# A change to a kernel

A Trainium2 kernel in raw Bass. Each change is traced through the code before it is run; then its result is given, and at the end why.

## The inputs

From the reference program:

~~~python
D_MODEL = 1024
BATCH = 1
SEQ = 2048
DEPTH = 1
DEC_BATCH = 8
DEC_SEQ = 8
PAST_LEN = 4096
PAGE_SIZE = 128
HD = 64
N_ATT_HEADS = D_MODEL // 128
ATT_WIDTH = N_ATT_HEADS * HD
MLSTM_HEADS = 4
MLSTM_WIDTH = D_MODEL - ATT_WIDTH
MLSTM_HD = MLSTM_WIDTH // MLSTM_HEADS
ROT_DIM = HD // 4
ROPE_THETA = 500000.0
DILATED = ((128, 1), (512, 4), (2048, 16))
MAX_WINDOW = 2048
BLOCK = 128
CONV_W = 4
CHUNK = 128
D_FF = 4 * D_MODEL
EPS = 1e-6
IN_SIZES = (ATT_WIDTH, ATT_WIDTH, ATT_WIDTH, 2 * MLSTM_WIDTH, MLSTM_WIDTH, MLSTM_WIDTH, 2 * MLSTM_HEADS)
IN_COLS = sum(IN_SIZES)
IN_SPLITS = tuple(int(s) for s in np.cumsum(IN_SIZES)[:-1])
kernel_name = 'dilated_swa_mlstm_hybrid_step'
_drawn_inputs = setup_inputs
def setup_inputs(seed: int = 0) -> dict:
    key = jax.random.key(seed)
    ks = jax.random.split(key, 20)
    nrm = jax.random.normal
    wb = min(MAX_WINDOW, PAST_LEN)
    f_bias = jnp.linspace(3.0, 6.0, MLSTM_HEADS, dtype=jnp.float32)[None, :] + 0.1 * nrm(ks[9], (DEPTH, MLSTM_HEADS))
    i_bias = 0.1 * nrm(ks[10], (DEPTH, MLSTM_HEADS))
    return {
        'x_prompt': nrm(ks[0], (BATCH, SEQ, D_MODEL), jnp.float32),
        'x_sample': nrm(ks[1], (DEC_BATCH, DEC_SEQ, D_MODEL), jnp.float32),
        'cache_win_k': nrm(ks[2], (DEPTH, DEC_BATCH, wb, N_ATT_HEADS, HD), jnp.float32),
        'cache_win_v': nrm(ks[3], (DEPTH, DEC_BATCH, wb, N_ATT_HEADS, HD), jnp.float32),
        'state_conv': nrm(ks[4], (DEPTH, DEC_BATCH, CONV_W - 1, 2 * MLSTM_WIDTH), jnp.float32),
        'state_C': 0.2 * nrm(ks[5], (DEPTH, DEC_BATCH, MLSTM_HEADS, MLSTM_HD, MLSTM_HD), jnp.float32),
        'state_n': 0.2 * nrm(ks[6], (DEPTH, DEC_BATCH, MLSTM_HEADS, MLSTM_HD), jnp.float32),
        'state_m': jax.random.uniform(ks[7], (DEPTH, DEC_BATCH, MLSTM_HEADS), jnp.float32, 0.0, 4.0),
        'norm1_g': 1.0 + 0.01 * nrm(ks[8], (DEPTH, D_MODEL)),
        'w_in': nrm(ks[11], (DEPTH, D_MODEL, IN_COLS)) * D_MODEL ** -0.5,
        'b_gate': jnp.concatenate([i_bias, f_bias], axis=-1),
        'w_conv': nrm(ks[12], (DEPTH, CONV_W, 2 * MLSTM_WIDTH)) * CONV_W ** -0.5,
        'b_conv': 0.01 * nrm(ks[13], (DEPTH, 2 * MLSTM_WIDTH)),
        'mh_norm_g': 1.0 + 0.01 * nrm(ks[14], (DEPTH, MLSTM_WIDTH)),
        'w_out': nrm(ks[15], (DEPTH, D_MODEL, D_MODEL)) * D_MODEL ** -0.5,
        'norm2_g': 1.0 + 0.01 * nrm(ks[16], (DEPTH, D_MODEL)),
        'w_up': nrm(ks[17], (DEPTH, D_MODEL, D_FF)) * D_MODEL ** -0.5,
        'w_down': nrm(ks[18], (DEPTH, D_FF, D_MODEL)) * D_FF ** -0.5,
        'norm_f_g': 1.0 + 0.01 * nrm(ks[19], (D_MODEL,)),
    }
def setup_inputs(seed=0):
    import zlib
    import numpy as np
    out = dict(_drawn_inputs(seed))
    spreads = {}
    factors = {'norm1_g': 2.942,
     'mh_norm_g': 45.689,
     'norm2_g': 32.355,
     'norm_f_g': 32.677,
     'b_conv': 8.0}
    for name, (base, spread) in spreads.items():
        noise = np.random.default_rng([zlib.crc32(name.encode()), seed]).standard_normal(out[name].shape)
        drawn = base * np.exp(spread * noise) if base else spread * noise
        out[name] = __import__('jax').numpy.asarray(drawn.astype(out[name].dtype))
    for name, factor in factors.items():
        out[name] = (out[name] * factor).astype(out[name].dtype)
    return out
~~~

## The kernel

This version passes the check below. Parts that the changes do not touch are left out, as marked.

~~~python
import numpy as np
import concourse.bass as bass
from concourse import mybir
from contextlib import ExitStack
F32 = mybir.dt.float32
F32R = mybir.dt.float32r
BF16 = mybir.dt.bfloat16
ALU = mybir.AluOpType
ACT = mybir.ActivationFunctionType
AX = mybir.AxisListType
P = 128
D = 1024
KC = D // P
SEQ = 2048
DEC_B, DEC_T = 8, 8
NS = DEC_B * DEC_T
NT = SEQ + NS
TILES = SEQ // P + 1
ROWS = TILES * P
H, HD = 8, 64
AW = H * HD
ROT = HD // 4
MH, MD = 4, 128
MW = MH * MD
# ... lines 25 to 27 left out
NEG = -1.0e30
NCH = SEQ // P
QK, KK, VK, OB, VB = range(5)
CONVW = 4
FRONT = 3 * KC * 512 + 2 * D + 2 * (4 + 8 * P) + 2 * (8 * P + NS)
SHARED_AT = FRONT
REC_AT = SHARED_AT + 2184
# ... lines 35 to 38 left out
class Chain:
    def __init__(self, eng, sem):
        self.eng, self.sem, self.n, self.moved = eng, sem, 0, 0
    def mark(self, ins):
        ins.then_inc(self.sem, 1)
        self.n += 1
# ... lines 45 to 51 left out
class _ChainLoop:
    def __init__(self, chain, trips, per):
        self.chain, self.trips, self.per = chain, trips, per
# ... lines 55 to 66 left out
class Norm:
    def __init__(self, nc, sem, tag, rows_of, xb, xn, small, gain, hi, lo, tr, ident):
        self.nc, self.rows_of, self.xb, self.xn, self.small, self.gain = nc, rows_of, xb, xn, small, gain
        self.hi, self.lo, self.tr, self.ident = hi, lo, tr, ident
        self.x_in = [sem(f"{tag}_x_in{s}") for s in range(2)]
        self.ssq, self.var, self.root, self.xn_ready, self.turned, self.hi_ready, self.lo_ready = (
            sem(f"{tag}_{n}") for n in ("ssq", "var", "root", "xn", "turned", "hi", "lo"))
    def load(self, sp, T, s, first):
        if not first:
            sp.wait_ge(self.xn_ready, T - 1)
        sp.dma_start(self.xb[:, s], self.rows_of(T)).then_inc(self.x_in[s], 16)
# ... lines 78 to 128 left out
    def sync_group(self, sp, n, between=None):
# ... lines 130 to 164 left out
    def pe_group(self, pe, n, after=None):
# ... lines 166 to 177 left out
        ins = nc.tensor.matmul(out, al, bh, start=False, stop=(k == n - 1))
# ... lines 179 to 188 left out
        ins = nc.tensor.matmul(out, a, bl, start=False, stop=(k == n - 1))
# ... lines 190 to 192 left out
def project(K):
    nc, sem = K.nc, K.sem
# ... lines 195 to 199 left out
    with ExitStack() as ctx:
        def sb(name, shape, dt=F32):
            return ctx.enter_context(nc.sbuf_tensor("p1_" + name, shape, dt))
        hT_hi = sb("hT_hi", [P, KC, 9 * P], F32R)
        hT_lo = sb("hT_lo", [P, KC, 9 * P], F32R)
        def front(name, at, shape, dt=F32):
            return K.place("p1_" + name, at, shape, dt)
# ... lines 207 to 217 left out
        small = sb("small", [P, 2, 8])
# ... lines 219 to 250 left out
        norm = Norm(nc, sem, "p1", lambda T: xv[T], xb, xn, small, gain, hT_hi, hT_lo,
# ... lines 252 to 267 left out
        def _(sp):
            def load_first():
                sp.dma_start(first_raw[:].rearrange("p k c -> p (k c)"), K.w_qk[0]).then_inc(wq_in, 16)
            def constants():
                sp.dma_start(gain[:], K.norm1_g.partition_broadcast(P)).then_inc(gain_in, 16)
# ... lines 273 to 277 left out
            def load_tile(x):
                n, src = x // 2, K.win[KK] if x % 2 else K.proj[QK]
                rows = src[P * n:P * (n + 1)]
                if x % 2:
                    rows = rows.rearrange("(e u) c -> u e c", u=16)
                sp.dma_start(staged[:, x], rows).then_inc(staged_in, 16)
# ... lines 284 to 725 left out
class GateTables:
# ... lines 727 to 730 left out
    def __init__(self, K, sb, bank):
        self.K, self.bank = K, bank
        R = self.R
        self.t = {n: sb("gt_" + n, [R, P]) for n in ("ig", "fg", "mag", "soft", "lf", "b", "u", "U", "g", "ng", "mt",
                                                     "w_in", "e_mt", "w_T", "ones")}
        col = sb("gt_col", [R, 8])
        self.MP, self.NGT, self.WTI, self.MN = (col[:, k:k + 1] for k in range(4))
        self.ends = sb("gt_ends", [MH, 2, NCH])
        self.msc = sb("gt_msc", [MH, NCH + 1])
        names = ("own", "pad", "gates_in", "ends_out", "ends_in", "m_out", "m_in", "ng_out",
                 "tabs_out", "fin", "act_step", "wti_in")
        self.s = {n: K.sem("gt_" + n) for n in names}
        self.ends_dram = K.dram("gate_ends", (2, self.RP))
        self.mprev_dram = K.dram("gate_mprev", (self.RP,))
        self.tab_dram = K.dram("gate_tab", (4, self.RS, DEC_T))
        self.wti_dram = K.dram("gate_wti", (R,))
# ... lines 747 to 756 left out
        K, s, t = self.K, self.s, self.t
# ... lines 758 to 763 left out
        K, nc, s, t = self.K, self.K.nc, self.s, self.t
# ... lines 765 to 771 left out
    def sync_m(self, sp):
        K, nc, s = self.K, self.K.nc, self.s
        RP = self.RP
        with nc.allow_non_contiguous_dma(reason="a few words"):
            sp.wait_ge(s["own"], self.M_DONE)
            sp.dma_start(self.mprev_dram.rearrange("(c h) -> h c", h=MH), self.msc[:, 0:NCH]).then_inc(s["m_out"], 16)
            sp.wait_ge(s["m_out"], 16)
            sp.dma_start(self.MP[0:RP, :], self.mprev_dram.rearrange("(r a) -> r a", a=1)).then_inc(s["m_in"], 16)
            sp.dma_start(K.o["m_prompt"].rearrange("a b (h c) -> (a b h) c", c=1), self.msc[:, NCH:NCH + 1]).then_inc(s["fin"], 16)
    def sync_weights(self, sp):
        K, nc, s, t = self.K, self.K.nc, self.s, self.t
        RP = self.RP
        with nc.allow_non_contiguous_dma(reason="a few words"):
# ... lines 785 to 790 left out
            sp.dma_start(K.wti[:], self.wti_dram.partition_broadcast(P)).then_inc(s["wti_in"], 16)
    def sync_sample(self, sp):
        K, nc, s, t = self.K, self.K.nc, self.s, self.t
        RP, R = self.RP, self.R
        with nc.allow_non_contiguous_dma(reason="a few words"):
            sp.dma_start(K.ng_sample, t["ng"][RP:R, 0:DEC_T]).then_inc(s["fin"], 16)
# ... lines 797 to 811 left out
        own = self.own = Chain(act, s["act_step"])
# ... lines 813 to 816 left out
        A, s, t, own = self.K.nc.scalar.activation, self.s, self.t, self.own
# ... lines 818 to 822 left out
        own.mark(A(self.WTI, self.MP, ACT.Exp, bias=self.NGT))
# ... lines 824 to 839 left out
    def dve_gates(self, dve):
# ... lines 841 to 844 left out
        chain.mark(v.tensor_scalar(t["ng"][:], t["g"][:], -1.0, None, ALU.mult))
        chain.link(v.tensor_tensor(t["mt"][:], t["b"][:], t["g"][:], ALU.add))
        chain.link(v.tensor_copy(self.NGT, t["ng"][:, P - 1:P]))
        assert chain.n == self.G_DONE
        chain.link(v.tensor_copy(self.MN, t["mt"][:, P - 1:P]))
        assert chain.n == self.LAST
    def dve_tables(self, dve, taken):
        K, s, RP = self.K, self.s, self.RP
# ... lines 853 to 860 left out
class Slots:
    BANKS = 4
    FIRST = 3
    def __init__(self):
        self.sets = []
        for n in range(NCH):
            for a in range(3):
                blocks = 1 if a == 2 or (n if a == 0 else n % 4) == 0 else 2
                for y in range(blocks):
                    self.sets.append((n, a, y, blocks, y == blocks - 1))
        self.count = len(self.sets)
        span = self.count - self.FIRST
        self.at = {}
        for q in range(4 * NCH):
            self.at.setdefault(self.FIRST + q * span // (4 * NCH), []).append(("S", "x", "in", "c")[q % 4] + str(q // 4))
        self.slot_of = {piece: g for g, pieces in self.at.items() for piece in pieces}
        order = []
        for g in range(self.count + 1):
            for piece in self.at.get(g, ()):
                order += self.groups(piece)
            if g:
                order += self.values(g - 1)
            if g < self.count:
                order += [("pt", g, 0), ("pt", g, 1)]
        self.place = {group: k for k, group in enumerate(order)}
        self.taken, counts = {}, {"a": 0, "d": 0}
        for group in order:
            by = "a" if group[0] == "x" or (group[0] == "pt" and (group[2] == 0 or self.busy(group[1]))) else "d"
            counts[by] += 1
            self.taken[group] = (by, counts[by])
        self.order = order
# ... lines 892 to 920 left out
def mix_prompt(K):
    nc, sem = K.nc, K.sem
    HW = HD + 2
    HV = HD + 1
    VW = MD + 1
    T = Slots()
    with ExitStack() as ctx:
        def sb(name, shape, dt=F32):
            return ctx.enter_context(nc.sbuf_tensor("mx_" + name, shape, dt))
        C = K.C
        staged = K.place("mx_staged", 0, [P, 2 * NCH, AW])
        later = [12 * AW]
        def front(name, *shape):
# ... lines 934 to 943 stand in the diff
        mk = sb("mk", [P, 5, P])
        top = sb("top", [P, 2, H])
        maskT = sb("maskT", [P, P])
        mq = sb("mq", [P, 2, MH, P])
        mkk = sb("mkk", [P, 2, MH, P])
# ... lines 949 to 955 stand in the diff
        hh, sq, hg, gs = front("hh", MH, MD), front("sq", MH, MD), front("hg", MH, MD), front("gs", MW)
        hb = front("hb", 2, MH, MD)
        sm = sb("sm", [P, 10, MH])
        sc = [ctx.enter_context(nc.psum_tensor(f"mx_sc{i}", [P, 2, 512], F32)) for i in range(2)]
        rot = [ctx.enter_context(nc.psum_tensor(f"mx_rot{i}", [P, 512], F32)) for i in range(4)]
        opening = [sc[0][:, 0], sc[0][:, 1], sc[1][:, 0], sc[1][:, 1]] + [r[:] for r in rot]
        s = {n: sem("mx_" + n) for n in (
            "staged_turned", "q_out", "k_out", "mk_in", "fills", "masked",
            "scores", "maxes", "exps", "made", "taken_a", "taken_d", "gain_in",
            "arg", "wm", "recip", "hh", "sq", "ms", "rms", "scale", "hg", "gs", "hb", "own", "pool_own", "next_in")}
        taken = {"a": s["taken_a"], "d": s["taken_d"]}
        v_in = [sem(f"mx_v_in{a}") for a in range(3)]
        q_ready = [sem(f"mx_q_ready{a}") for a in range(3)]
# ... lines 969 to 976 stand in the diff
        def queries(t, a, n):
            if a == 0:
                return t[P * n:P * (n + 1)]
            if a == 1:
                return t[0:SEQ].rearrange("(b p r) c -> r b p c", p=P, r=4)[n // 4, n % 4]
            return t[0:SEQ].rearrange("(p r) c -> r p c", r=16)[n]
        def keys(t, a, n):
            if a == 0:
                return [(slice(0, P), t[P * n:P * (n + 1)].rearrange("(e u) c -> u e c", u=16))]
            if a == 1:
                i, j = n // 4, n % 4
                return [(slice(32 * x, 32 * (x + 1)),
                         t[512 * j + P * x:512 * j + P * (x + 1)].rearrange("(e w r) c -> r w e c", w=4, r=4)[i]) for x in range(4)]
            return [(slice(0, P), t[0:SEQ].rearrange("(p r) c -> r p c", r=16)[n])]
# ... lines 991 to 1007 left out
        def _(sp):
            def load_v(a, n):
                for r, src in keys(K.win[VK], a, n):
                    sp.dma_start(v_raw[a][r], src).then_inc(v_in[a], 16)
            def load_ml(m):
                p, t = m % 2, slice(m * P, (m + 1) * P)
                sp.dma_start(mq[:, p], qkt[0:MH, :, t].rearrange("h p t -> p h t")).then_inc(qkv_in[p], 16)
                sp.dma_start(mkk[:, p], qkt[MH:2 * MH, :, t].rearrange("h p t -> p h t")).then_inc(qkv_in[p], 16)
                sp.dma_start(vx[:, p, :, 0:MD], K.proj[VB, t, :].rearrange("p (h d) -> p h d", h=MH)).then_inc(qkv_in[p], 16)
                sp.dma_start(ob[:, p], K.proj[OB, t, :]).then_inc(qkv_in[p], 16)
            def load_gb(m):
                p = m % 2
                sp.dma_start(gb[:, p], K.ng_rows[MH * m:MH * (m + 1), :].partition_broadcast(P)).then_inc(gb_in[p], 16)
# ... lines 1021 to 1028 left out
            sp.dma_start(mhg[:], K.ins["mh_norm_g"].partition_broadcast(P)).then_inc(s["gain_in"], 16)
            for a in range(3):
                for n in range(LEAD[a]):
                    sp.wait_ge(v_ready[a], n + 1)
                    load_v(a, n + 1)
            for g in range(T.count + 6):
                for m in T.pieces(g - 1, "c"):
                    if m + 2 < NCH:
# ... lines 1037 to 1039 left out
                        load_gb(m + 2)
                if 2 <= g < T.count + 2 and T.sets[g - 2][4]:
                    n, a = T.sets[g - 2][0:2]
                    after(sp, T.taken[T.values(g - 2)[-1]])
                    sp.dma_start(queries(K.parts[a], a, n), part[a][:, n % 2].rearrange("p h c -> p (h c)")).then_inc(part_out[a][n % 2], 16)
# ... lines 1045 to 1050 stand in the diff
                    load_sample_rows(K, sp, s["next_in"])
                for m in T.pieces(g - 5, "in"):
                    sp.wait_ge(s["hb"], m + 1)
# ... lines 1054 to 1064 stand in the diff
            own = Chain(pool, s["pool_own"])
            own.mark(g_.memset(maskT[:], 0.0))
            for a in range(3):
                own.mark(g_.memset(vh[a][:, :, :, HD:HV], 1.0))
            own.wait()
            own.link(g_.affine_select(out=maskT[:], in_=maskT[:], compare_op=ALU.is_ge, fill=NEG, base=0,
                                      pattern=[[1, P]], channel_multiplier=-1))
            def values_in(a, n):
# ... lines 1073 to 1075 left out
                g_.tensor_copy(vh[a][:, n % 2, :, 0:HD], v_raw[a][:].rearrange("p (h d) -> p h d", h=H)).then_inc(v_ready[a], 1)
            def arguments(m):
# ... lines 1078 to 1080 left out
                g_.tensor_tensor(arg[:], gb[:, p], maskT[:].rearrange("p (a t) -> p a t", a=1).broadcast_to([P, MH, P]),
                                 ALU.add).then_inc(s["arg"], 1)
# ... lines 1083 to 1093 left out
            pool.wait_ge(s["q_out"], NCH)
# ... lines 1095 to 1098 left out
            for g in range(T.count + 6):
                for m in T.pieces(g - 1, "in"):
# ... lines 1101 to 1106 left out
                    g_.tensor_tensor(gs[:], ob[:, m % 2], mhg[:], ALU.mult).then_inc(s["gs"], 1)
# ... lines 1108 to 1112 left out
                if 2 <= g < T.count + 2 and T.sets[g - 2][4]:
                    n, a = T.sets[g - 2][0:2]
                    if n + LEAD[a] < NCH:
                        values_in(a, n + LEAD[a])
                if g < T.count and T.sets[g][1] and T.sets[g][2] == 0 and T.sets[g][0] + 1 < NCH:
                    queries_in(T.sets[g][1], T.sets[g][0] + 1)
                for m in T.pieces(g - 2, "S"):
                    if m + 1 < NCH:
                        arguments(m + 1)
                for m in T.pieces(g - 4, "in"):
                    pool.wait_ge(s["hg"], m + 1)
                    pool.wait_ge(s["scale"], m + 1)
                    if m >= 2:
                        pool.wait_ge(hb_out[m % 2], 16 * (m // 2))
                    g_.tensor_tensor(hb[:, m % 2], hg[:], bc(sm[:, 8]), ALU.mult).then_inc(s["hb"], 1)
        @block.scalar
        def _(act):
            A = nc.scalar.activation
            nc.scalar.preload_act_table_set(LN_EXP)
            for n in range(NCH):
# ... lines 1133 to 1144 left out
            def weights(m):
                act.wait_ge(s["arg"], m + 1)
                if m:
                    after(act, T.taken["S", m - 1, 0])
                for h in range(MH):
                    ins = A(wm[:, h], arg[:, h], ACT.Exp, bias=K.tab_p[:, 0, MH * m + h:MH * m + h + 1])
                ins.then_inc(s["wm"], 1)
            act.wait_ge(s["k_out"], NCH)
# ... lines 1153 to 1181 left out
        def _(dve):
            v = nc.vector
            chain = Chain(dve, s["own"])
            v.memset(vx[:, :, :, MD:VW], 1.0).then_inc(s["fills"], 1)
# ... lines 1186 to 1196 left out
            def maxes(g):
                n, a, y, blocks, _ = T.sets[g]
                if y == 0 and n >= 2:
                    dve.wait_ge(part_out[a][n % 2], 16 * (n // 2))
# ... lines 1201 to 1283 left out
        def _(pe):
# ... lines 1285 to 1292 left out
            pe.wait_ge(s["q_out"], NCH)
            pe.wait_ge(s["k_out"], NCH)
# ... lines 1295 to 1320 left out
            def values(g):
# ... lines 1322 to 1324 left out
                pe.wait_ge(v_ready[a], n + 1)
# ... lines 1326 to 1373 left out
class OutHead:
    def __init__(self, K):
        place, sem = K.place, K.sem
        self.K = K
        self.w_hi = place("out_w_hi", 0, [P, KC, D], F32R)
        at = REC_AT
        self.w_raw = place("out_w_raw", at, [P, KC, D])
        self.w_lo = place("out_w_lo", at, [P, KC, D], F32R)
        self.pt = [place("out_pt0", at + 8192, [P, 3, H, HD + 2]), place("out_pt1", SHARED_AT, [P, 3, H, HD + 2])]
        ma0, mb0 = place("out_ma0", at + 9776, [P, AW]), place("out_mb0", at + 10288, [P, AW])
        self.st = place("out_st", at + 10800, [P, 2, 8, 3, H])
        mb1 = place("out_mb1", SHARED_AT + 1584, [P, AW])
        at = 8192
        ma1 = place("out_ma1", at, [P, AW])
        self.ma, self.mb = (ma0, ma1), (mb0, mb1)
        self.xt = [place(f"out_xt{q}", at + 512 + D * q, [P, D]) for q in range(3)]
        self.prod = place("out_prod", at + 3584, [P, 3, H, HD])
        self.mT_hi = place("out_mT_hi", at + 5120, [P, 2, KC, P], F32R)
        self.mT_lo = place("out_mT_lo", at + 7168, [P, 2, KC, P], F32R)
        self.xn = place("out_xn", at + 9216, [P, D])
        self.small = place("out_small", at + 10240, [P, 8])
        self.prod_first = place("out_prod_first", TOP, [P, 3, H, HD])
        self.xg = place("out_xg", TOP + 17408, [P, D])
        self.w_in = [sem(f"out_w_in{q}") for q in range(4)]
        self.w_hi_ready = [sem(f"out_w_hi{q}") for q in range(4)]
        self.w_lo_ready = [sem(f"out_w_lo{q}") for q in range(4)]
        self.tile_in = [sem(f"out_tile_in{q}") for q in range(2)]
        self.shifted, self.exps, self.mixed, self.own = (sem("out_" + n) for n in ("shifted", "exps", "mixed", "own"))
    def load_w(self, sp, q):
        sp.dma_start(self.w_raw[:, 2 * q:2 * q + 2], self.K.ins["w_out"][:, 2 * q:2 * q + 2, :]).then_inc(self.w_in[q], 16)
    def load(self, sp, t):
        K, p, rows = self.K, t % 2, slice(t * P, (t + 1) * P)
        sp.dma_start(self.pt[p][:], K.parts[:, rows, :].rearrange("a p (h c) -> p a h c", h=H)).then_inc(self.tile_in[p], 16)
        sp.dma_start(self.mb[p][:], K.mix[rows, AW:D]).then_inc(self.tile_in[p], 16)
# ... lines 1408 to 1443 left out
class MlpHead:
    def __init__(self, K):
        place, sem = K.place, K.sem
        self.hT_hi = place("mlp_hT_hi", TOP, [P, KC, 6 * P], F32R)
        self.hT_lo = place("mlp_hT_lo", TOP + 6144, [P, KC, 6 * P], F32R)
        self.gain2 = place("mlp_gain2", TOP + 12288, [P, D])
        self.wu_raw = place("mlp_wu_raw", TOP + 13312, [P, KC, 256])
        self.wu_hi0 = place("mlp_wu_hi0", TOP + 15360, [P, KC, 256], F32R)
        self.wu_lo0 = place("mlp_wu_lo0", TOP + 17408, [P, KC, 256], F32R)
        self.wu_in, self.wu_hi_ready, self.wu_lo_ready = sem("mlp_wu_in"), sem("mlp_wu_hi"), sem("mlp_wu_lo")
        self.x2_out = [sem(f"out_x2_out{q}") for q in range(3)]
KT = 13
OLD = 12 * P
KEYS = OLD + NS
QW = 32
def sample_tables():
# ... lines 1460 to 1464 left out
    n = OLD + DEC_T
# ... lines 1466 to 1468 left out
    new[OLD:] = True
# ... lines 1470 to 1472 left out
    count = d16.astype(np.float32) + d4 + d1
    assert (d1.sum(1) == 129).all() and (d4.sum(1) == 129).all() and (d16.sum(1) == 129).all()
    mask = np.where(count > 0, np.log(np.maximum(count, 1.0)), NEG).astype(np.float32)
    mask_new = np.full((DEC_T, DEC_B, DEC_B, DEC_T), NEG, np.float32)
    for b in range(DEC_B):
        mask_new[:, b, b, :] = mask[:, OLD:]
    rows = P // DEC_T
    return np.tile(mask[:, 0:OLD], (rows, 1)), np.tile(mask_new.reshape(DEC_T, DEC_B, NS), (rows, 1, 1))
# ... lines 1481 to 1485 left out
class Turns:
    BANKS = 3
    def __init__(self):
        order = [("q", 0, 0), ("new", 0, 0)]
        for b in range(DEC_B + 1):
            if b < DEC_B:
                order += [("k", b, x) for x in range(12)]
            if b:
                order += [("p", b - 1, i) for i in range(4)]
        self.place = {g: n for n, g in enumerate(order)}
        self.copied, counts = [], {"a": 0, "d": 0}
        for kind, b, i in order:
            by = "a" if i % 2 == 0 and kind != "new" else "d"
            counts[by] += 1
            self.copied.append((by, counts[by]))
# ... lines 1501 to 1511 left out
    sp.dma_start(dst[:, 0:8], cache[b].rearrange("(i r) c -> i r c", r=16)[:, 0:8]).then_inc(landed, 16)
    sp.dma_start(dst[:, 8:12], cache[b, WB - 512:WB, :].rearrange("(i r) c -> i r c", r=4)).then_inc(landed, 16)
def load_sample_rows(K, sp, landed):
    sp.dma_start(K.qs[:], K.proj[QK, SEQ:NT, :]).then_inc(landed, 16)
    sp.dma_start(K.knew[:], K.proj[KK, SEQ:NT, :]).then_inc(landed, 16)
# ... lines 1517 to 1522 stand in the diff
    BH = DEC_B * MH
    S0 = SEQ
    PAIRS = H // 2
    T = Turns()
    with ExitStack() as ctx:
        def sb(name, shape, dt=F32):
            return ctx.enter_context(nc.sbuf_tensor("sm_" + name, shape, dt))
# ... lines 1530 to 1536 stand in the diff
            return K.place("sm_" + name, at, list(shape))
        kin = [K.k_first, sb("kin", [P, 12, AW])]
        later = [12 * AW]
        def front(name, *shape):
            at, later[0] = later[0], later[0] + -(-int(np.prod(shape)) // 8) * 8
            assert later[0] <= FRONT
            return K.place("sm_" + name, at, [P, *shape])
        vin = [front("vin0", 12, AW), sb("vin", [P, 12, AW])]
# ... lines 1545 to 1582 stand in the diff
        def after(eng, out):
            eng.wait_ge(copied[out[0]], out[1])
        @block.sync
        def _(sp):
            def load_k(b):
# ... lines 1588 to 1605 stand in the diff
            for kind, name in ((KK, "k"), (VK, "v")):
                sp.dma_start(K.o[f"win_{name}_sample"][0].rearrange("b s h d -> b s (h d)")[:, WB - DEC_T:WB, :],
                             K.proj[kind, S0:S0 + NS, :].rearrange("(b t) c -> b t c", b=DEC_B)).then_inc(s["rows_out"], 16)
            for b in range(DEC_B - 1):
                if b + 2 < DEC_B:
                    sp.wait_ge(s["turned"], T.turned("k", b, 11))
                    load_k(b + 2)
                if b == 5:
                    sp.wait_ge(s["fin"], 16 * 3)
                    sp.wait_ge(s["C_out"], 16 * MH)
# ... lines 1616 to 1621 left out
                if b == 3:
                    sp.wait_ge(s["hb_ready"], 1)
                    sp.dma_start(K.mix[S0:S0 + NS, AW:D], obs[:]).then_inc(s["fin"], 16)
# ... lines 1625 to 1629 left out
            for t in range(2):
                O.load(sp, t)
            sp.wait_ge(s["o_ready"], DEC_B)
            for h in range(H):
                r, e = QW * (h // 2) + DEC_T * (h % 2), h % 2
                sp.dma_start(K.mix[S0:S0 + NS, HD * h:HD * (h + 1)].rearrange("(b t) d -> t b d", t=DEC_T),
# ... lines 1636 to 1638 left out
        def _(pool):
            g = nc.gpsimd
            own = Chain(pool, s["pool_own"])
            g.memset(qz[:], 0.0).then_inc(s["clear"], 1)
            g.memset(vx[:, :, MD:VW], 1.0).then_inc(s["clear"], 1)
            g.memset(qm[:], 0.0).then_inc(s["clear"], 1)
            by_head = Cs[:].rearrange("p (b h) c -> p b h c", h=MH)
            for h in range(MH):
                pool.dma_start(by_head[:, :, h, 0:MD], K.ins["state_C"][:, h].rearrange("b d e -> d b e")).then_inc(s["C_in"], 16)
            pool.wait_ge(s["arg_in"], 16 * (MH + 1))
            own.mark(g.tensor_tensor(arg[:], arg[:], maskS[:].rearrange("p (a t) -> p a t", a=1).broadcast_to([NS, MH, NS]), ALU.add))
            pool.wait_ge(s["ml_in"], 16 * NML)
            own.mark(g.tensor_tensor(obs[:], obs[:], mhg[:], ALU.mult))
            pool.wait_ge(s["clear"], 3)
            for h in range(MH):
                own.mark(g.tensor_copy(qm[:, h].rearrange("p (b x) -> p b x", x=72)[:, :, 0:DEC_T],
                                       mq[:, h].rearrange("p (b t) -> p b t", b=DEC_B)))
            assert own.n == 6
            pool.wait_ge(s["C_new"], 12)
            for h in range(MH):
                pool.dma_start(K.o["C_sample"][0, :, h].rearrange("b d e -> d b e"), by_head[:, :, h, 0:MD]).then_inc(s["C_out"], 16)
# ... lines 1660 to 1664 left out
        def rows(x):
            return P if x < 12 else NS
        @block.scalar
        def _(act):
            A = nc.scalar.activation
            nc.scalar.preload_act_table_set(LN_EXP)
            own = Chain(act, s["act_ml"])
# ... lines 1672 to 1679 left out
            def exps(b):
                p = b % 2
                act.wait_ge(s["maxed"], b + 1)
                A(pr[:, p], pr[:, p], ACT.Exp, bias=st[:, p, 4:5], accum_out=st[:, p, 5:6]).then_inc(s["exps"], 1)
# ... lines 1684 to 1691 left out
            act.wait_ge(s["clear"], 3)
            for e in range(2):
                r = slice(HD * e, HD * (e + 1))
# ... lines 1695 to 1697 left out
            act.wait_ge(s["pe_ml"], 1)
            own.mark(A(Cs[:, :, MD:VW].rearrange("p e a -> p (e a)"), bank[ML[0]][:, 0:BH], ACT.Copy))
            keys(0)
            exps(0)
            act.wait_ge(s["pool_own"], 1)
            for h in range(MH):
                ins = A(arg[:, h], arg[:, h], ACT.Exp, bias=K.tab_s[:, 0, h:h + 1])
            own.mark(ins)
            act.wait_ge(s["pe_ml"], 3)
            for e in range(2):
                ins = A(num[:, 2 * e:2 * e + 2], bank[ML[e]][0:NS, 0:2 * VW].rearrange("p (h c) -> p h c", h=2), ACT.Copy)
            own.mark(ins)
# ... lines 1710 to 1724 left out
        def _(dve):
# ... lines 1726 to 1778 left out
            def kwms(half):
                for h in (2 * half, 2 * half + 1):
                    if half:
                        dve.wait_ge(s["dC"], 6)
# ... lines 1783 to 1785 left out
            def states(half):
                for i, group in enumerate(DC[half]):
                    n = 6 * half + i
                    dve.wait_ge(s["dC"], n + 1)
# ... lines 1790 to 1793 left out
                    ins.then_inc(s["C_new"], 1)
            dve.wait_ge(s["turned"], T.turned("new", 0, 0))
            v.tensor_copy(knT[:], bank[T.bank("new", 0, 0)][:, 0:PAIRS * NS].rearrange("p (c t) -> p c t", c=PAIRS)).then_inc(s["copied_d"], 1)
            dve.wait_ge(s["tab_in"], 32)
            first_half(0)
            dve.wait_ge(s["pe_ml"], 2)
            chain.mark(v.tensor_tensor(kw[:], bank[ML[0]][0:NS, :].rearrange("p (h d) -> p h d", h=MH), bc(K.tab_s[:, 3], MD), ALU.mult))
            dve.wait_ge(s["act_ml"], 2)
# ... lines 1802 to 1805 left out
            dve.wait_ge(s["pe_ml"], 4)
            dve.wait_ge(s["act_ml"], 3)
# ... lines 1808 to 1811 left out
            dve.wait_ge(s["ml_in"], 16 * NML)
# ... lines 1813 to 1829 left out
            dve.wait_ge(s["act_ml"], 5)
# ... lines 1831 to 1835 left out
            dve.wait_ge(s["pool_own"], 2)
            v.tensor_tensor(obs[:], hh.rearrange("p h d -> p (h d)"), obs[:], ALU.mult).then_inc(s["hb_ready"], 1)
# ... lines 1838 to 1850 left out
        def _(pe):
# ... lines 1852 to 1911 left out
            def states(half):
                pe.wait_ge(s["kwm"], 2 * half + 2)
                for i, group in enumerate(DC[half]):
                    n = 6 * half + i
                    if n >= 2:
                        pe.wait_ge(s["C_new"], n - 1)
                    for k, (h, b) in enumerate(group):
                        ins = mm(bank[ML[n % 2]][:, VW * k:VW * (k + 1)], kwm[:, h % 2, b], vx[:, h], start=True, stop=True)
                    ins.then_inc(s["dC"], 1)
# ... lines 1921 to 1924 left out
            tp(bank[ML[0]][:, 0:BH], n32[:], ident[0:BH, 0:BH]).then_inc(s["pe_ml"], 1)
            for h in range(MH):
                mm(bank[ML[1]][0:NS, NS * h:NS * (h + 1)], mkk[:, h], mq[:, h], start=True, stop=True)
            pe.wait_ge(s["act_ml"], 1)
            for h in range(MH):
                ins = tp(bank[ML[0]][0:NS, P * h:P * (h + 1)], mkk[:, h], ident[:])
            ins.then_inc(s["pe_ml"], 1)
# ... lines 1932 to 1934 left out
            pe.wait_ge(s["clear"], 3)
            pe.wait_ge(s["ml_in"], 16 * NML)
# ... lines 1937 to 1939 left out
            ins.then_inc(s["pe_ml"], 1)
            first_half(1)
            second_half(0)
            pe.wait_ge(s["act_ml"], 3)
            pe.wait_ge(s["pool_own"], 6)
            pe.wait_ge(s["C_in"], 16 * MH)
# ... lines 1946 to 1949 left out
            ins.then_inc(s["pe_ml"], 1)
# ... lines 1951 to 1956 left out
            pe.wait_ge(s["C_new"], 12)
            tp(bank[ML[0]][0:BH, 0:MD], Cs[:, :, MD:VW].rearrange("p e a -> p (e a)"), ident[:])
            tp(bank[ML[0]][0:MH, MD:2 * MD], K.C[:, :, MD:VW].rearrange("p h a -> p (h a)"), ident[:]).then_inc(s["n_turned"], 1)
# ... lines 1960 to 1964 left out
def project_out(K):
    nc, sem = K.nc, K.sem
    NP = SEQ // P
    HEAD = 6
    with ExitStack() as ctx:
        O, M = K.out, K.to_mlp
        xt, xn, small, xg = O.xt, O.xn, O.small, O.xg
# ... lines 1972 to 1983 left out
        def _(sp):
# ... lines 1985 to 1988 left out
            sp.dma_start(M.gain2[:], K.ins["norm2_g"].partition_broadcast(P)).then_inc(gain_in, 16)
            for t in range(NP + 1):
# ... lines 1991 to 1993 left out
                if t + 2 == NP:
                    sp.wait_ge(K.mix_out, 16 * H)
                    sp.dma_start(O.ma[0][0:NS], K.mix[SEQ:NT, 0:AW]).then_inc(rows_in, 16)
                    sp.dma_start(O.mb[0][0:NS], K.mix[SEQ:NT, AW:D]).then_inc(rows_in, 16)
# ... lines 1998 to 2018 left out
        def _(act):
# ... lines 2020 to 2042 left out
            for t in range(NP + 2):
                if 0 <= t - 1 < HEAD:
# ... lines 2045 to 2048 left out
                    A(xn[:], xt[n % 3][:], ACT.Square, accum_out=small[:, 0:1]).then_inc(ssq, 1)
# ... lines 2050 to 2053 left out
                if 0 <= t - 1 < HEAD:
                    n = t - 1
                    act.wait_ge(var, n + 1)
                    A(small[:, 2:3], small[:, 1:2], ACT.Ln).then_inc(root, 1)
                    act.wait_ge(root, 2 * n + 1)
                    A(small[:, 3:4], small[:, 2:3], ACT.Exp, scale=-0.5).then_inc(root, 1)
# ... lines 2060 to 2063 left out
                if 0 <= t - 1 < HEAD:
# ... lines 2065 to 2067 left out
                    A(xn[:], xg[:], ACT.Copy, scale=small[:, 7:8]).then_inc(scaled, 1)
# ... lines 2069 to 2072 left out
        def _(dve):
# ... lines 2074 to 2085 left out
            def add(t):
                rows, x = width(t), xt[t % 3]
                dve.wait_ge(x_in[t % 3], 16 * (t // 3) + 16)
                for e in range(2):
                    dve.wait_ge(prod_mm, 2 * t + e + 1)
                    v.tensor_tensor(x[0:rows, 512 * e:512 * e + 512], x[0:rows, 512 * e:512 * e + 512],
                                    bank[4 + 2 * (t % 2) + e][0:rows, :], ALU.add).then_inc(added, 1)
# ... lines 2093 to 2120 left out
            for t in range(NP + 2):
# ... lines 2122 to 2127 left out
                if 0 <= t - 1 < HEAD:
                    dve.wait_ge(ssq, t)
                    v.tensor_scalar(small[:, 1:2], small[:, 0:1], 1.0 / D, EPS, ALU.mult, ALU.add).then_inc(var, 1)
# ... lines 2131 to 2188 left out
def mlp(K):
    nc, sem = K.nc, K.sem
# ... lines 2191 to 2195 left out
    with ExitStack() as ctx:
        def sb(name, shape, dt=F32):
            return ctx.enter_context(nc.sbuf_tensor("mlp_" + name, shape, dt))
# ... lines 2199 to 2202 left out
        small = sb("small", [P, 2, 8])
# ... lines 2204 to 2221 left out
        down_mm, summed, own = sem("mlp_down_mm"), sem("mlp_summed"), sem("mlp_own")
# ... lines 2223 to 2234 left out
        def _(sp):
# ... lines 2236 to 2244 left out
            for g in range(G):
                if g == 0:
# ... lines 2247 to 2249 left out
                    sp.dma_start(gain_f[:], K.ins["norm_f_g"].partition_broadcast(P)).then_inc(gain_f_in, 16)
# ... lines 2251 to 2347 left out
        def _(act):
# ... lines 2349 to 2394 left out
            def squares(T):
# ... lines 2396 to 2399 left out
                A(xn[:, p], xb[:, p], ACT.Square, accum_out=small[:, p, 0:1]).then_inc(ssq, 1)
            def roots(T):
                p = T % 2
                act.wait_ge(var, T + 1)
                A(small[:, p, 2:3], small[:, p, 1:2], ACT.Ln).then_inc(root, 1)
                act.wait_ge(root, 2 * T + 1)
                A(small[:, p, 3:4], small[:, p, 2:3], ACT.Exp, scale=-0.5).then_inc(root, 1)
# ... lines 2407 to 2442 left out
            for g in range(G):
# ... lines 2444 to 2467 left out
                if more:
# ... lines 2469 to 2473 left out
                    for T in range(T0, T0 + n):
                        act.wait_ge(newton, T + 1)
                        act.wait_ge(gained, T + 1)
                        A(xn[:, T % 2], xb[:, T % 2], ACT.Copy, scale=small[:, T % 2, 7:8]).then_inc(scaled, 1)
# ... lines 2478 to 2677 left out
class Kernel:
    pass
def mixers(K):
    with ExitStack() as ctx:
        def sb(name, shape):
            return ctx.enter_context(K.nc.sbuf_tensor("shared_" + name, shape, F32))
        K.k_first = K.place("k_first", 0, [P, 12, AW])
        K.C = sb("C", [P, MH, MD + 1])
        K.qs, K.knew = sb("qs", [NS, AW]), sb("knew", [NS, AW])
# ... lines 2687 to 2692 stand in the diff
        kept = K.sem_count()
        mix_prompt(K)
        K.end_stage(kept)
        mix_sample(K)
        K.end_stage(kept)
INPUTS = [
    ("x", (ROWS, D)), ("norm1_g", (D,)), ("rot", (P, 2, TILES, 2 * ROT)), ("w_gate", (P, KC, 8)), ("b_gate", (8,)),
    ("w_conv", (P, 8, CONVW)), ("b_conv", (P, 8)), ("k_scale", (P, 8)), ("state_conv", (24, 2 * MW)),
    ("w_qk", (8, P, KC * P)), ("w_tok", (5, P, KC, 512)),
    ("cache_k", (DEC_B, WB, AW)), ("cache_v", (DEC_B, WB, AW)),
    ("state_C", (DEC_B, MH, MD, MD)), ("state_n", (DEC_B, MH, MD)), ("state_m", (DEC_B * MH, 1)),
    ("prompt_mask", (P, 5, P)), ("sample_mask", (P, OLD)), ("sample_mask_new", (P, DEC_B, NS)), ("chunk_mask", (NS, NS)), ("token_seq", (NS, DEC_B)),
    ("mh_norm_g", (MW,)), ("w_out", (P, KC, D)), ("norm2_g", (D,)),
    ("w_up", (16, P, KC, 256)), ("w_down", (16, P, 2, D)), ("norm_f_g", (D,)),
]
OUTPUTS = [
    ("y_prompt", (1, SEQ, D)), ("y_sample", (DEC_B, DEC_T, D)),
    ("win_k_prompt", (1, 1, WB, H, HD)), ("win_v_prompt", (1, 1, WB, H, HD)),
    ("conv_prompt", (1, 1, CONVW - 1, 2 * MW)), ("C_prompt", (1, 1, MH, MD, MD)),
    ("n_prompt", (1, 1, MH, MD)), ("m_prompt", (1, 1, MH)),
    ("win_k_sample", (1, DEC_B, WB, H, HD)), ("win_v_sample", (1, DEC_B, WB, H, HD)),
    ("conv_sample", (1, DEC_B, CONVW - 1, 2 * MW)), ("C_sample", (1, DEC_B, MH, MD, MD)),
    ("n_sample", (1, DEC_B, MH, MD)), ("m_sample", (1, DEC_B, MH)),
]
def hybrid_step(nc, ins, outs, debug=None):
    K = Kernel()
    K.nc, K.o = nc, outs
    K.x, K.norm1_g, K.rot, K.w_gate, K.b_gate = (ins[n] for n in ("x", "norm1_g", "rot", "w_gate", "b_gate"))
    K.w_conv, K.b_conv, K.k_scale, K.state_conv = (ins[n] for n in ("w_conv", "b_conv", "k_scale", "state_conv"))
    K.w_qk, K.w_tok, K.ins = ins["w_qk"], ins["w_tok"], ins
    K.new_conv_prompt = outs["conv_prompt"].rearrange("a b w c -> (a b w) c")
    K.new_conv_sample = outs["conv_sample"].rearrange("a b w c -> (a b w) c")
# ... lines 2725 to 2727 left out
    K.proj = dram("proj", (5, ROWS, AW))
    K.win = {KK: outs["win_k_prompt"].rearrange("a z s h d -> (a z s) (h d)"),
             VK: outs["win_v_prompt"].rearrange("a z s h d -> (a z s) (h d)")}
    K.qkt = dram("qkt", (8, P, NT))
    K.dram = dram
    K.parts = dram("parts", (3, SEQ, H * (HD + 2)))
    K.mix = dram("mix", (ROWS, D))
    K.x2 = dram("x2", (ROWS, D))
    K.gate_rows = dram("gate_rows", (2, NCH * MH, P))
    K.gate_sample = dram("gate_sample", (2, DEC_B * MH, DEC_T))
    K.ng_rows = dram("ng_rows", (NCH * MH, P))
    K.ng_sample = dram("ng_sample", (DEC_B * MH, DEC_T))
    with ExitStack() as ctx:
        stage_sems = []
        def sem(name):
            stage_sems.append(nc.alloc_semaphore(name=name))
            return stage_sems[-1]
        K.sem = sem
        K.ident = ctx.enter_context(nc.sbuf_tensor("ident", [P, P], F32))
        K.tab_p = ctx.enter_context(nc.sbuf_tensor("tab_p", [P, 4, NCH * MH], F32))
        K.tab_s = ctx.enter_context(nc.sbuf_tensor("tab_s", [NS, 4, MH], F32))
        K.wti = ctx.enter_context(nc.sbuf_tensor("wti", [P, (NCH + DEC_B) * MH], F32))
        K.ident_ready, K.ident_value = ctx.enter_context(nc.semaphore("ident_ready")), 2
# ... lines 2751 to 2761 left out
        K.end_stage, K.sem_count = end_stage, lambda: len(stage_sems)
        front_at = K.front_at = -(-nc.sbuf_base // 32) * 32
        with nc.sbuf_tensor("front", [P, FRONT], F32):
            K.place = lambda name, at, shape, dt=F32: nc.alloc_sbuf_tensor_at(name, shape, dt, offset=front_at + 4 * at)
# ... lines 2766 to 2774 left out
def lay_out(i):
# ... lines 2776 to 2778 left out
    qk0 = 3 * AW
# ... lines 2780 to 2786 left out
    pos[SEQ:NT] = np.tile(4096 + np.arange(DEC_T), DEC_B)
# ... lines 2788 to 2794 left out
    mask, mask_new = sample_tables()
    chunk_mask, token_seq = sample_chunk_tables()
# ... lines 2797 to 2822 left out
    ins = {n: nc.dram_tensor("in_" + n, s, F32, kind="ExternalInput").ap() for n, s in INPUTS}
# ... lines 2824 to 2827 left out
~~~

## The check

Each version is built for the chip and then run in the instruction-level simulator with its race detector on. The run must end, and the outputs must be finite and agree with the reference within bounds. A version can fail by a data race, a semaphore race, a deadlock, NaN or inf, wrong values, a read of memory that it has not written, or a refusal by the build. The simulator fills memory that was never written with NaN and refuses most reads of bytes that still belong to an earlier tile.

## Change 1, to the kernel above

~~~diff
--- before.py
+++ after.py
@@ -934,10 +934,12 @@
             at, later[0] = later[0], later[0] + -(-int(np.prod(shape)) // 8) * 8
             assert later[0] <= FRONT
             return K.place("mx_" + name, at, [P, *shape])
+        assert -(-nc.sbuf_base // 32) * 32 == K.front_at + 4 * REC_AT
+        mhg = sb("mhg", [P, MW])
+        v_raw = [sb(f"v_raw{a}", [P, AW]) for a in range(3)]
         qT = sb("qT", [P, H // 2, SEQ])
         kT = sb("kT", [P, H // 2, SEQ])
         qg = [None] + [sb(f"qg{a}", [P, 2, H // 2, P]) for a in (1, 2)]
-        v_raw = [sb(f"v_raw{a}", [P, AW]) for a in range(3)]
         vh = [sb(f"vh{a}", [P, 2, H, HV]) for a in range(3)]
         probs, probsT = front("probs", 2, 1024), front("probsT", 2, 1024)
         part = [front(f"part{a}", 2, H, HW) for a in range(3)]
@@ -949,7 +951,6 @@
         vx = sb("vx", [P, 2, MH, VW])
         gb = sb("gb", [P, 2, MH, P])
         ob = sb("ob", [P, 2, MW])
-        mhg = sb("mhg", [P, MW])
         arg = sb("arg", [P, MH, P])
         wm = sb("wm", [P, MH, P])
         scT, kw, num = front("scT", MH, P), front("kw", MH, P), front("num", MH, VW)
@@ -969,8 +970,7 @@
         v_ready = [sem(f"mx_v_ready{a}") for a in range(3)]
         qkv_in = [sem(f"mx_ml_in{p}") for p in range(2)]
         gb_in = [sem(f"mx_gb_in{p}") for p in range(2)]
-        part_out = [[sem(f"mx_part_out{a}{p}") for p in range(2)] for a in range(3)]
-        hb_out = [sem(f"mx_hb_out{p}") for p in range(2)]
+        part_out, hb_out = K.part_out, K.hb_out
         DMAS = (1, 4, 1)
         LEAD = (1, 1, 2)
         qkt = K.qkt
@@ -1045,6 +1045,10 @@
                     if n + LEAD[a] + 1 < NCH:
                         sp.wait_ge(v_ready[a], n + LEAD[a] + 1)
                         load_v(a, n + LEAD[a] + 1)
+                if g == T.count:
+                    for a in range(3):
+                        sp.wait_ge(v_ready[a], NCH)
+                    K.small.load(K, sp)
                 if g == 20:
                     sp.wait_ge(s["staged_turned"], 2 * NCH)
                     load_window(sp, K.k_first, K.ins["cache_k"], 0, s["next_in"])
@@ -1054,11 +1058,6 @@
                     sp.dma_start(K.mix[m * P:(m + 1) * P, AW:D], hb[:, m % 2].rearrange("p h d -> p (h d)")).then_inc(hb_out[m % 2], 16)
             sp.dma_start(K.o["C_prompt"][0, 0].rearrange("h d e -> d h e"), C[:, :, 0:MD]).then_inc(K.state_out, 16)
             sp.wait_ge(s["next_in"], 16 * (2 + SAMPLE_ROWS))
-            for a in range(3):
-                for p in range(2):
-                    sp.wait_ge(part_out[a][p], 16 * (NCH // 2))
-            for p in range(2):
-                sp.wait_ge(hb_out[p], 16 * (NCH // 2))
         @block.gpsimd
         def _(pool):
             g_ = nc.gpsimd
@@ -1517,6 +1516,25 @@
     sp.dma_start(K.mkk[:], K.qkt[MH:2 * MH, :, SEQ:NT].rearrange("h p t -> p h t")).then_inc(landed, 16)
     sp.dma_start(K.mq[:], K.qkt[0:MH, :, SEQ:NT].rearrange("h p t -> p h t")).then_inc(landed, 16)
     sp.dma_start(K.n32[:], K.ins["state_n"].rearrange("b h d -> (b h) d")).then_inc(landed, 16)
+class SmallHomes:
+    def __init__(self, K):
+        place, at = K.place, REC_AT + MW
+        self.arg = place("sm_arg", at, [NS, MH, NS])
+        self.maskS = place("sm_maskS", at + 256, [NS, NS])
+        self.vx = place("sm_vx", at + 320, [NS, MH, MD + 1])
+        self.seq1 = place("sm_seq1", at + 840, [NS, DEC_B])
+        self.obs = place("sm_obs", at + 848, [NS, MW])
+        self.mhg = place("sm_mhg", REC_AT, [NS, MW])
+        self.arg_in, self.ml_in = K.sem("sm_arg_in"), K.sem("sm_ml_in")
+    def load(self, K, sp):
+        rows = slice(SEQ, SEQ + NS)
+        for h in range(MH):
+            sp.dma_start(self.arg[:, h].rearrange("p (b t) -> p b t", b=DEC_B),
+                         K.ng_sample.rearrange("(b h) t -> h b t", h=MH)[h].partition_broadcast(NS)).then_inc(self.arg_in, 16)
+        sp.dma_start(self.maskS[:], K.ins["chunk_mask"]).then_inc(self.arg_in, 16)
+        sp.dma_start(self.vx[:, :, 0:MD], K.proj[VB, rows, :].rearrange("p (h d) -> p h d", h=MH)).then_inc(self.ml_in, 16)
+        sp.dma_start(self.seq1[:], K.ins["token_seq"]).then_inc(self.ml_in, 16)
+        sp.dma_start(self.obs[:], K.proj[OB, rows, :]).then_inc(self.ml_in, 16)
 def mix_sample(K):
     nc, sem = K.nc, K.sem
     VW = MD + 1
@@ -1530,7 +1548,7 @@
         O = K.out
         assert -(-nc.sbuf_base // 32) * 32 == K.front_at + 4 * REC_AT
         sb("rec", [P, REC])
-        rec_at = [REC_AT]
+        rec_at = [REC_AT + MW + 1360]
         def rec(name, *shape):
             at, rec_at[0] = rec_at[0], rec_at[0] + -(-int(np.prod(shape[1:])) // 8) * 8
             assert rec_at[0] <= TOP
@@ -1545,38 +1563,36 @@
         vnew = sb("vnew", [NS, AW])
         kT = sb("kT", [P, 2, PAIRS, 512])
         knT = sb("knT", [P, PAIRS, NS])
-        mask, mask_new, pr = front("mask", OLD), front("mask_new", DEC_B, NS), front("pr", 2, KEYS)
+        pr = front("pr", 2, KEYS)
         pT = sb("pT", [P, KT, P])
         qs, knew, mq, mkk, n32 = K.qs, K.knew, K.mq, K.mkk, K.n32
         qz = front("qz", DEC_B, PAIRS, QW)
+        mask, mask_new = front("mask", OLD), front("mask_new", DEC_B, NS)
         osb = sb("osb", [P, DEC_B, 2 * HD])
         st = sb("st", [P, 2, 8])
+        small = K.small
+        vx, arg, obs, mhg, maskS, seq1 = small.vx, small.arg, small.obs, small.mhg, small.maskS, small.seq1
         Cs = rec("Cs", P, BH, VW)
         kwm = rec("kwm", NS, 2, DEC_B, MD)
-        vx = rec("vx", NS, MH, VW)
-        arg = rec("arg", NS, MH, NS)
         scT = rec("scT", NS, MH, NS)
         qm = rec("qm", P, MH, 576)
         kw = rec("kw", NS, MH, MD)
         num = rec("num", NS, MH, VW)
-        obs = rec("obs", NS, MW)
-        mhg = rec("mhg", NS, MW)
         hh = knew[:].rearrange("p (h d) -> p h d", h=MH)
         sq = qs[:].rearrange("p (h d) -> p h d", h=MH)
-        maskS = rec("maskS", NS, NS)
-        seq1 = rec("seq1", NS, DEC_B)
         sm = rec("sm", NS, 10, MH)
         bank = [ctx.enter_context(nc.psum_tensor(f"sm_bank{i}", [P, 512], F32)) for i in range(8)]
         SC, PV, ML = (3, 4), 5, (6, 7)
         s = {n: sem("sm_" + n) for n in (
-            "arg_in", "ml_in", "C_in", "C_out", "tab_in", "clear", "pe_ml", "act_ml", "own", "pool_own", "dC", "C_new",
+            "C_in", "C_out", "tab_in", "clear", "pe_ml", "act_ml", "own", "pool_own", "dC", "C_new",
             "hb_ready", "fin", "rows_out", "turned", "copied_a", "copied_d", "scores", "masked", "maxed", "exps", "inverse",
             "summed", "o_ready", "vnew_in", "kwm", "n_turned", "n_rows")}
+        s["arg_in"], s["ml_in"] = small.arg_in, small.ml_in
         k_in = [sem(f"sm_k_in{p}") for p in range(2)]
         v_in = [sem(f"sm_v_in{p}") for p in range(2)]
         copied = {"a": s["copied_a"], "d": s["copied_d"]}
         block = ctx.enter_context(nc.Block(no_gpsimd_drain=True))
-        NML = 4
+        NML = 3
         MEAN_SQUARE = 11
         DC = [[(h, b) for h in half for b in range(DEC_B)] for half in ((0, 1), (2, 3))]
         DC = [[part[i:i + 3] for i in range(0, 16, 3)] for part in DC]
@@ -1588,18 +1604,14 @@
                 load_window(sp, kin[b % 2], K.ins["cache_k"], b, k_in[b % 2])
             def load_v(b):
                 load_window(sp, vin[b % 2], K.ins["cache_v"], b, v_in[b % 2])
-            x = s["ml_in"]
+            load_k(1)
+            for a in range(3):
+                for p in range(2):
+                    sp.wait_ge(K.part_out[a][p], 16 * (NCH // 2))
+            for p in range(2):
+                sp.wait_ge(K.hb_out[p], 16 * (NCH // 2))
             sp.dma_start(mask[:], K.ins["sample_mask"]).then_inc(s["tab_in"], 16)
             sp.dma_start(mask_new[:], K.ins["sample_mask_new"]).then_inc(s["tab_in"], 16)
-            for h in range(MH):
-                sp.dma_start(arg[:, h].rearrange("p (b t) -> p b t", b=DEC_B),
-                             K.ng_sample.rearrange("(b h) t -> h b t", h=MH)[h].partition_broadcast(NS)).then_inc(s["arg_in"], 16)
-            sp.dma_start(maskS[:], K.ins["chunk_mask"]).then_inc(s["arg_in"], 16)
-            sp.dma_start(vx[:, :, 0:MD], K.proj[VB, S0:S0 + NS, :].rearrange("p (h d) -> p h d", h=MH)).then_inc(x, 16)
-            sp.dma_start(seq1[:], K.ins["token_seq"]).then_inc(x, 16)
-            sp.dma_start(obs[:], K.proj[OB, S0:S0 + NS, :]).then_inc(x, 16)
-            sp.dma_start(mhg[:], K.ins["mh_norm_g"].partition_broadcast(NS)).then_inc(x, 16)
-            load_k(1)
             sp.dma_start(vnew[:], K.proj[VK, S0:S0 + NS, :]).then_inc(s["vnew_in"], 16)
             load_v(0)
             load_v(1)
@@ -2687,6 +2699,9 @@
         K.mq, K.mkk = sb("mq", [P, MH, NS]), sb("mkk", [P, MH, NS])
         K.n32 = sb("n32", [DEC_B * MH, MD])
         K.state_out, K.mix_out = K.sem("state_out"), K.sem("mix_out")
+        K.small = SmallHomes(K)
+        K.part_out = [[K.sem(f"mx_part_out{a}{p}") for p in range(2)] for a in range(3)]
+        K.hb_out = [K.sem(f"mx_hb_out{p}") for p in range(2)]
         K.to_mlp = MlpHead(K)
         K.mlp_sems = K.sem_count()
         K.out = OutHead(K)
~~~

### Trace

1. Hunks in order.
 - mix_prompt: assert on `nc.sbuf_base`; `mhg` and `v_raw` become its first `sb` tensors.
 - `part_out`, `hb_out` now come from `K`.
 - sp at `g == T.count`: waits for `v_ready`, then `K.small.load`.
 - The end waits on `part_out`/`hb_out` leave mix_prompt.
 - New `SmallHomes`: six placed tensors, two semaphores, seven DMAs.
 - mix_sample: `rec_at` starts at `REC_AT + MW + 1360`; `mask`, `mask_new` move behind `pr`, `qz`; six `rec` tensors go; `NML` 4 to 3; sp's opening is reordered.
 - mixers creates the new objects before `K.to_mlp`.

2. Where do the small homes lie? In words from REC_AT, `mx_mhg` takes 0..512 and `v_raw0..2` take 512..2048, since each is 512 words and mix_prompt's only earlier placement is `K.place`. SmallHomes: arg 512..768, maskS 768..832, vx 832..1348 (4 x 129 = 516), seq1 1352..1360, obs 1360..1872. All except mhg lie inside the three `v_raw`. The new assert is the one mix_sample already makes at the same nesting depth, after the same shared tensors, so it should hold.

3. Are the `v_raw` bytes free when the load is issued? `values_in` ends in `.then_inc(v_ready[a], 1)` on the copy that reads `v_raw[a]`. sp waits `v_ready[a] >= NCH` = 16 for each a. LEAD tiles plus the loop's `n + LEAD[a] < NCH` give exactly 16 copies per a, so the wait follows the last reader. The Trainium skill's GPSIMD page puts an instruction's completion after all eight cores, so one increment covers every partition. All `load_v` DMAs into those bytes were consumed by those copies.

4. Can that wait deadlock? T.sets has 31 + 28 + 16 = 75 entries. Pool makes the last copies at g = slot + 2, where the slot is the last one of n = 14 (LEAD 1) or n = 13 (LEAD 2). Five sets belong to n = 15 (2 + 2 + 1), so the latest n = 14 slot is 69, that of a = 2; with LEAD 1 the a = 1 one is 68. Pool is therefore at g of about 70 to 71. Before that it can wait for `hb_out` of m - 2. Pieces advance about 4.5 slots per m (span 72 over 64 pieces, four pieces each), so sp stores hb m - 2, at slot + 5, about eight iterations before pool needs it at slot(m) + 4. sp has issued that well before g = 75. No cycle.

5. Is mhg valid in mix_sample? `sm_mhg` has no load now. The bytes REC_AT 0..512 were written by `sp.dma_start(mhg[:], K.ins["mh_norm_g"].partition_broadcast(P))`, covering partitions 0..63, with the same gain vector. mix_prompt only reads them (`ob * mhg` into `gs`). Does anything overwrite them before pool's `obs * mhg`? `sb("rec")` is only an allocation, and `rec` starts at 1872. `out_w_raw` covers them, but its loads sit beyond the waits in step 9. The values are defined under the other name and physically the same.

6. Counts. `arg_in` gets 4 + 1 = 5 increments of 16, and pool waits 16 * (MH + 1) = 80. `ml_in` gets vx, seq1, obs = 48 = 16 * NML. Both semaphores are made before `kept = K.sem_count()`, as `part_out` and `hb_out` are, so the cut at mix_prompt's end is taken after them; end_stage's body is left out. The ones column `vx[:, :, MD:VW]` is memset in mix_sample by gpsimd, disjoint from the DMA's 0:MD, and PE waits `clear` 3.

7. With the waits gone from mix_prompt's end, which bytes may still be read by outgoing DMAs? The front there: probs 6144..8192, probsT ..10240, part 10240..13408 (3 x 1056), scT ..13920, kw ..14432, num ..14952, hh ..15464, sq ..15976, hg ..16488, gs ..17000, hb 17000..18024. FRONT is 12288 + 2048 + 2056 + 2176 = 18568.
 In mix_sample: vin0 6144..12288, pr 12288..15488, qz 15488..16512, mask 16512..18048, mask_new 18048..18560, within FRONT.

8. Does something write part or hb before the moved waits? qz, memset at once by pool, touches sq, hg and 24 words of gs, none of them a DMA source; hb starts at 17000, beyond 16512. In the old order qz would have been at 17536 and hit hb, so the reorder matters. mask overlaps hb and is loaded after the `hb_out` waits. vin0 overlaps part and `load_v(0)` is after them. pr overlaps part1 and part2: DVE does `dve.wait_ge(s["tab_in"], 32)` before `first_half(0)`, and the mask DMAs are issued by sp after all eight waits; ACT's `exps` waits for `maxed`. The body of `first_half` is left out, but the printed wait precedes it. `load_k(1)`, now first, writes `sm_kin`, an `sb` beyond rec, where mix_prompt kept engine-read tensors and landed loads. The final values, 16 * 8 = 128 per semaphore, match 8 stores per parity. `O.load` reads `K.parts` and `K.mix` on sp after these waits.

9. The rec region moved; are the early OutHead loads still ordered? New layout: Cs 1872..6000, kwm ..8048, scT ..8304, qm ..10608, kw ..11120, num ..11640, sm ..11680, the same end as before (the removed six add to 520 + 256 + 512 + 512 + 64 + 8 = 1872), so the TOP assert holds. `out_w_raw` 0..8192 now also covers maskS, seq1, obs and mhg; pt0 8192..9776 covers scT's tail and qm; mb0 10288..10800 covers qm and kw. The b == 5 branch waits `fin` 48 and `C_out` 64. `C_out` follows `C_new` 12, hence all `dC`, so vx, kw and kwm are read out. The obs store follows `hb_ready`, which follows pool's mask and mhg products, PE's qm reads through `pe_ml`, and DVE's num work. seq1's reader is in unprinted lines; the printed lines give it no later use.

10. Do the earlier loads see written DRAM? `K.proj[VB]`, `K.proj[OB]` rows SEQ.. come from project, an earlier stage. `K.ng_sample` is written by `sync_sample` with `fin`; its caller is left out, while mix_prompt itself already uses `K.tab_p` and `K.ng_rows` with no GateTables call in its printed lines. Nothing printed puts that write after g = 75.

11. Builder matters: names `sm_arg` and the rest are each placed once now. The new placements precede the allocations over them, as OutHead's do. Every operand keeps its engine and shape. Ten more semaphores persist into later stages.

12. Forecast: no fault is established. The riskiest new access is the mask load over hb and the pr writes over part while stores may be in flight; the moved `part_out`/`hb_out` waits, with `tab_in`, close both. A pass is expected, with the unprinted end_stage and `ng_sample` ordering as the residue.

Verdict before the run: it passes the check (chance of passing: 83 in 100).

### Result

The version read memory that it had not written, or went out of bounds.

~~~text
RuntimeError: Attempt to read data for sbuf tensor sm_mhg_5013 (id: 70) accessed memory that's potentially conflicting with
  - mx_mhg (line 929, 
~~~

## Trying a fix

The message, cut inside its second line, says that a read of `sm_mhg` reached bytes that still belong to `mx_mhg`. mix_prompt fills them with `sp.dma_start(mhg[:], K.ins["mh_norm_g"].partition_broadcast(P))` through `mx_mhg`. The change dropped mix_sample's own load (`NML` 4 to 3) and placed `sm_mhg` at `REC_AT`, so pool's `obs * mhg` reads the right values through a tile that nothing has written. Step 5 saw the two names but took equal addresses as enough. The repair has to make the writer and both readers use one tile. A second load would need a wait for the last `gs` and would bring back the dropped DMA. The other five small homes are written through their own names.

~~~diff
--- before.py
+++ after.py
@@ -936,5 +936,6 @@
             return K.place("mx_" + name, at, [P, *shape])
         assert -(-nc.sbuf_base // 32) * 32 == K.front_at + 4 * REC_AT
-        mhg = sb("mhg", [P, MW])
+        sb("mhg_home", [P, MW])
+        mhg = K.small.mhg
         v_raw = [sb(f"v_raw{a}", [P, AW]) for a in range(3)]
         qT = sb("qT", [P, H // 2, SEQ])
@@ -1525,5 +1526,5 @@
         self.seq1 = place("sm_seq1", at + 840, [NS, DEC_B])
         self.obs = place("sm_obs", at + 848, [NS, MW])
-        self.mhg = place("sm_mhg", REC_AT, [NS, MW])
+        self.mhg = place("sm_mhg", REC_AT, [P, MW])
         self.arg_in, self.ml_in = K.sem("sm_arg_in"), K.sem("sm_ml_in")
     def load(self, K, sp):
@@ -1661,5 +1662,5 @@
             own.mark(g.tensor_tensor(arg[:], arg[:], maskS[:].rearrange("p (a t) -> p a t", a=1).broadcast_to([NS, MH, NS]), ALU.add))
             pool.wait_ge(s["ml_in"], 16 * NML)
-            own.mark(g.tensor_tensor(obs[:], obs[:], mhg[:], ALU.mult))
+            own.mark(g.tensor_tensor(obs[:], obs[:], mhg[0:NS], ALU.mult))
             pool.wait_ge(s["clear"], 3)
             for h in range(MH):
~~~

The gain is now written and read through `sm_mhg` in both stages. `mhg_home` keeps the same 512 words reserved, so `v_raw` and all later tiles stay put, and no semaphore count changes. The slice `mhg[0:NS]` restores the shape that `obs` has. Pool's read of `arg`, which comes earlier in its stream, was not refused, so tiles written in mix_prompt evidently survive into mix_sample. The remaining risk is a later race around the moved waits or in left-out lines. Chance of passing: 85 in 100.

The patched version passed the check.

The run confirms that one tile for the gain satisfies the check; the patched version was not run on a chip. By the printed code it does the same as before, with the same DMA, addresses and reads, so only the check is quiet. The early loads and `NML` 3 stay, so nothing is given up. "The repair has to" is too strong: a second load was possible, and only one issued before mix_prompt's last product would need the `gs` wait.

## Why change 1 failed

The deciding rule is the check's own: most reads of bytes that still belong to an earlier tile are refused, whatever they hold, and pool's `obs * mhg` is such a read. Before the change, mix_sample's own load, counted in `ml_in` at `NML` 4, wrote the tile that pool read.

By the code, the refused read would find the right gain on partitions 0 to 63, as no printed write touches them in between; only the checker objects to it.

The trace in hindsight. Step 5 had the exact place: "The values are defined under the other name and physically the same." It never put the check's stated rule to this read, although step 1 had counted the six placed tensors and `NML` 4 to 3. Step 12 then ranked the mask load as the riskiest access and left this read out.

Step 1 miscounts: `SmallHomes.load` issues eight DMAs, not seven, four for `arg` and one each for `maskS`, `vx`, `seq1` and `obs`; step 6's 5 + 3 has the right count.

To carry over. When a change lets a read rely on values that an earlier write left at the same address, check that the read goes through the tensor that was written; in this simulator most reads through a second tensor placed over those bytes, and not itself written there since, are refused even if the bytes are right.
